# A change to a kernel

A Trainium2 kernel in raw Bass. Each change is traced through the code before it is run; then its result is given, and at the end why.

## The inputs

From the reference program:

~~~python
D_MODEL = 1024
BATCH = 1
SEQ = 256
DEPTH = 2
HEAD_DIM = 64
ATTN_SCALE = HEAD_DIM ** -0.5
ROPE_THETA = 10000.0
Q_BLOCK = 128
NEG_INF = -1e30
NORM_EPS = 1e-6
A_HEADS = D_MODEL // (4 * HEAD_DIM)
A_KV_HEADS = max(1, A_HEADS // 2)
A_WINDOW = 128
B_HEADS = D_MODEL // (4 * HEAD_DIM)
B_KV_HEADS = 1
CMP_STRIDE = 16
CMP_LEN = 2 * CMP_STRIDE
CMP_HIDDEN = 4 * HEAD_DIM
SLC_LEN = 64
SLC_TOPK = 16
NSA_WINDOW = 512
SLC_FORCED_SCORE = 1e9
C_HEAD_DIM = 128
C_HEADS = D_MODEL // (2 * C_HEAD_DIM)
CONV_WIDTH = 4
GDN_CHUNK = 64
D_FF_RAW = -(-8 * D_MODEL // 3)
D_FF = -(-D_FF_RAW // 256) * 256
A_Q = A_HEADS * HEAD_DIM
A_KV = A_KV_HEADS * HEAD_DIM
B_Q = B_HEADS * HEAD_DIM
B_KV = B_KV_HEADS * HEAD_DIM
B_GATES = 3 * B_HEADS
C_QK = C_HEADS * C_HEAD_DIM
MIX_WIDTH = A_Q + B_Q + C_QK
IN_SPLITS = (A_Q, A_KV, A_KV, B_Q, B_KV, B_KV, B_KV, B_KV, B_KV, B_KV, B_GATES, 3 * C_QK, C_QK, C_HEADS, C_HEADS)
IN_WIDTH = sum(IN_SPLITS)
N_HEADS = 16
A_HEADS_2 = 8
def setup_inputs(seed=0):
    out = dict(first_inputs(seed))
    for name, value in second_inputs(seed + 1).items():
        if name != "x":
            out[name + "_2"] = value
    return out
def setup_inputs(seed=0):
    import zlib
    import numpy as np
    out = dict(_drawn_inputs(seed))
    spreads = {}
    factors = {'attn_sinks': 5.828,
     'cmp_pe_k': 8.0,
     'cmp_pe_v': 3.861,
     'idx_k_norm_2': 3.211,
     'ffn_norm_2': 2.752,
     'conv_b_2': 2.769,
     'final_norm_2': 2.835}
    for name, (base, spread) in spreads.items():
        noise = np.random.default_rng([zlib.crc32(name.encode()), seed]).standard_normal(out[name].shape)
        drawn = base * np.exp(spread * noise) if base else spread * noise
        out[name] = jnp.asarray(drawn.astype(out[name].dtype))
    for name, factor in factors.items():
        out[name] = (out[name] * factor).astype(out[name].dtype)
    return out
~~~

## The kernel

This version passes the check below. Parts that the changes do not touch are left out, as marked.

~~~python
import concourse.bass as bass
from concourse import mybir
from contextlib import ExitStack
F32 = mybir.dt.float32
F32R = mybir.dt.float32r
ALU = mybir.AluOpType
ACT = mybir.ActivationFunctionType
AX = mybir.AxisListType
P = 128
S = 256
QT = S // P
D = 1024
# ... lines 13 to 18 left out
CH = 512
HALF = KT * CH // 2
AHEAD = 3
ADA_L = 6 * D // CH
ADA = L1 * ADA_L
ADA_FIRST = 2 * D // CH
# ... lines 25 to 39 left out
MOD_COL = 256
# ... lines 41 to 51 left out
class Chain:
    def __init__(self, eng, sem):
        self.eng, self.sem, self.n = eng, sem, 0
    def mark(self, ins):
        self.n += 1
        ins.then_inc(self.sem, 1)
# ... lines 58 to 62 left out
def hybrid_then_mixture(nc, xT, c, vec1, vec2, consts, dist, table, ada, w_mix, w_tok, w_cmp, w_out, w_gu, w_dn,
# ... lines 64 to 67 left out
    count = dict(chunk=0, event=0, tile=0)
    chunk_end = []
    ada_at = []
    KINDS = dict(columns=((2, 4), (1, 2, 3, 4)), tokens=((1, 3), (2, 3)), rows=((1, 3), (2, 3)),
                 down=((1, 2), (2,)), tail=((1,), (1,)), compress=((), ()))
    def phase(name, kinds, size=HALF):
        ph = phases[name] = dict(n0=count["chunk"], e0=count["event"], t0=count["tile"], u0=len(halves), chunks=len(kinds),
                                 at=[], kinds=kinds, tile_event=[])
# ... lines 76 to 89 left out
        count["tile"] = ph["t0"] + len(ph["tile_event"])
        ph["u1"] = len(halves)
    def ada_chunks(n):
        for _ in range(n):
            if late_ada(len(ada_at)):
                ada_at.extend([None] * (2 + ADA_FIRST))
            ada_at.append(count["chunk"])
            chunk_end.append(("sums", len(ada_at)))
            count["chunk"] += 1
    def late_ada(m):
        return ADA_L - 2 <= m < ADA_L + ADA_FIRST or m >= ADA - 2
    NEXT_ADA = (1, 1, 5, 7)
    UP, DOWN, OUT = ["columns"] * 11, ["down"] * 8, ["columns"] * 2
    ada_chunks(ADA_FIRST)
    for l in range(L1):
        phase(f"conv{l}", ["columns"] * 3)
        phase(f"tok{l}", ["rows"], KT * TOKW // 2)
# ... lines 107 to 121 left out
    phase("down1", DOWN, FT * P // 2)
    ada_at.extend([None] * 2)
    ada_alone = [m for m in range(ADA) if ada_at[m] is None]
# ... lines 125 to 130 stand in the diff
    norm_input = [None, "out0", "dn0", "out1", "dn1", None, "o0", "down0", "o1", "down1"]
    in_place = 4
    late_norms = ("dn1", "down0")
# ... lines 134 to 141 left out
    with ctx:
        def sb(name, shape):
            return ctx.enter_context(nc.sbuf_tensor(name, shape, F32))
        def sem(name):
            return ctx.enter_context(nc.semaphore(name))
# ... lines 147 to 161 left out
        mod = sb("mod", [P, L1, 48])
# ... lines 163 to 221 left out
        X = mix[:, 4:8, :].rearrange("p c (a n) -> p (c a) n", a=2)
# ... lines 223 to 226 left out
        U = view(3072, NCH, GD)
# ... lines 228 to 240 left out
        acc = view(18432, 2, CH)
        ada_late = view(19008, KT, CH)
        late_sums = pT[:, :, 0, :]
# ... lines 244 to 256 left out
        bank = ctx.enter_context(nc.psum_tensor("bank", [P, 8, 512], F32))
# ... lines 258 to 261 left out
        def vec(l, name):
            at, n = V1[name]
            return v1[:, l, at:at + n]
# ... lines 265 to 267 left out
        def const(name):
            at, n = CN[name]
            return cn[:, at:at + n]
        ident = const("ident")
        upper = const("upper")
# ... lines 273 to 286 left out
        gemm_freed = sem("gemm_freed")
# ... lines 288 to 299 left out
        acc_ready = sem("acc_ready")
        rows_ready = sem("rows_ready")
        half_copied = sem("half_copied")
# ... lines 303 to 308 stand in the diff
        std_ready = sem("std_ready")
        hn_ready = sem("hn_ready")
        h_hi_ready = sem("h_hi_ready")
# ... lines 312 to 391 left out
        LO, HI = slice(0, HD), slice(HD, P)
        def hybrid_units(l):
            us = []
            for qt in range(QT):
                qs, w = slice(qt * P, qt * P + P), P * (qt + 1)
                rows = [(0, LO), (1, LO), (0, HI), (1, HI)]
# ... lines 398 to 427 left out
        def biased_units(q0, k0, v0, groups, bset, g0, sel, step=2):
            us = []
            for g in range(groups):
                for qt in range(QT):
                    qs, w = slice(qt * P, qt * P + P), P * (qt + 1)
                    rows = [(0, LO), (1, LO), (0, HI), (1, HI)]
# ... lines 434 to 460 left out
        def _(sp):
            sp.dma_start(c_in[:, :], c).then_inc(c_loaded, 16)
            def load(n, src, size):
                if n >= SLOTS:
                    kind, value = chunk_end[n - SLOTS]
                    sp.wait_ge(gemm_ready if kind == "event" else acc_ready, value)
# ... lines 467 to 488 left out
            for l in range(L1):
# ... lines 490 to 500 left out
                for j, at in enumerate(phases[f"conv{l}"]["at"]):
                    if l == j == 0:
                        kind, value = chunk_end[at - SLOTS]
                        sp.wait_ge(acc_ready, value)
# ... lines 505 to 531 left out
            sp.wait_ge(gemm_freed, phases["first"]["t0"])
# ... lines 533 to 547 left out
        def _(pe):
            def chunk_in(n):
                pe.wait_ge(slot_in[n % SLOTS], 16 * (n // SLOTS + 1))
            def tile_free(name, j):
                t0 = phases[name]["t0"]
                if name.startswith(("tok", "in")):
                    pe.wait_ge(gemm_freed, t0 + j - 3)
                elif j >= 4:
                    pe.wait_ge(gemm_freed, t0 + j - 3)
                elif j == 0 and t0:
                    pe.wait_ge(gemm_freed, t0)
# ... lines 559 to 634 left out
            def norm_sums(n):
                for k in range(KT):
                    if n in added:
                        if 0 < k < KT - 2:
                            continue
                        if k == 0:
                            pe.wait_ge(sq_added, added.index(n) + 1)
                        else:
                            pe.wait_ge(sq_ready, sq_before[n] + k - 2)
                    elif k % 2 == 0:
                        pe.wait_ge(sq_ready, sq_before[n] + k // 2 + 1)
                    last = nc.tensor.matmul(bank[:, 7, 0:S], const("ones"), h[:, k, :],
                                            start=(k == 0), stop=(k == KT - 1))
                last.then_inc(ssq_ready, 1)
            def stream_on(count, src=cn[:, 0:CH]):
                for _ in range(count):
                    nc.tensor.matmul(bank[:, 6, :], const("ones"), src, start=True, stop=True)
            def ada_dots(m):
                chunk_in(ada_at[m])
                w = ring[:, ada_at[m] % SLOTS, :].rearrange("p (k n) -> p k n", k=KT)
                for k in range(KT):
                    rows = slice(32 * (k % 4), 32 * (k % 4) + 32)
                    last = nc.tensor.matmul(bank[rows, ada_bank(m), :], c_wide[:, k, :], w[:, k, :],
                                            start=k < 4, stop=k >= 4, tile_position=(0, 32 * (k % 4)))
                last.then_inc(rows_ready, 2)
            def half_dots(m, half):
# ... lines 661 to 666 stand in the diff
                for k in range(KT):
                    rows = slice(32 * (k % 4), 32 * (k % 4) + 32)
                    last = nc.tensor.matmul(bank[rows, 7, 0:S], c_wide[:, k, :], w[:, k, half * S:half * S + S],
                                            start=k < 4, stop=k >= 4, tile_position=(0, 32 * (k % 4)))
                last.then_inc(rows_ready, 1)
            def modulations(m0, m1):
                for m in range(m0, m1):
# ... lines 674 to 686 stand in the diff
                    pe.wait_ge(logits_done, u)
                else:
                    first = stages["hybrid0"][0] if u < stages["hybrid0"][1] else stages["hybrid1"][0]
# ... lines 690 to 694 left out
                    last = nc.tensor.matmul(bank[:, U["bank"] + s // 2, (s % 2) * S:(s % 2) * S + U["w"]],
                                            U["q"][s], U["k"][s], start=True, stop=True)
                last.then_inc(scores_ready, 1)
            def transposes(u):
# ... lines 699 to 703 left out
                for kt, n in key_tiles(u):
                    for s in range(NG):
                        last = nc.tensor.transpose(bank[0:n, 4 + kt, s * P:s * P + P],
                                                   units[u]["lg"][:, s, kt * P:kt * P + n], ident)
                last.then_inc(trans_ready, 1)
            def values(u):
                U = units[u]
# ... lines 711 to 714 left out
                for heads in U["pv"]:
                    for kt, n in tiles:
                        for lo, hi, rows, col, v in heads:
                            last = nc.tensor.matmul(
                                bank[rows, 6, col * P:(col + hi - lo) * P], v(kt), pT[0:n, u % 2, kt, lo * P:hi * P],
# ... lines 720 to 734 left out
            def rotate(l, t):
                pe.wait_ge(gemm_freed, phases[f"in{l}"]["t0"] + t + 1)
# ... lines 737 to 784 left out
            def mixing(l):
# ... lines 786 to 788 left out
                for kv in range(2):
# ... lines 790 to 792 left out
                    for k in range(CMP_PAIRS):
                        rows = slice(32 * (k % 4), 32 * (k % 4) + 32)
# ... lines 795 to 799 left out
                pe.wait_ge(gemm_freed, phases[f"out{l}"]["t0"])
# ... lines 801 to 807 left out
                for j in range(4):
                    last = nc.tensor.matmul(bank[:, 7, 16 * j:16 * j + N_CMP], cmp_part[:, j * P:j * P + P],
                                            const("pick")[:, 0:N_CMP], start=True, stop=True)
# ... lines 811 to 819 left out
                w2k = vec(l, "w2k").rearrange("p (a n) -> p a n", a=2)
                w2v = vec(l, "w2v").rearrange("p (a n) -> p a n", a=2)
# ... lines 822 to 827 left out
                for lv in range(LEVELS):
                    here, there = (0, 2) if lv % 2 == 0 else (2, 0)
                    pe.wait_ge(mb_ready, l * LEVELS + lv + 1)
                    for half in range(2):
                        if lv:
                            pe.wait_ge(x_upd, l * 2 * LEVELS + 2 * (lv - 1) + half + 1)
                        for i in range(4):
                            ch = 4 * half + i
                            last = nc.tensor.matmul(bank[:, here + half, i * P:i * P + P], MbT[:, lv % 2, ch, :],
# ... lines 837 to 847 stand in the diff
                            there = here
                        for i in range(4):
                            ch = 4 * half + i
# ... lines 851 to 862 left out
                    if lv < 6:
                        half_dots(m + lv, 1)
# ... lines 865 to 905 left out
            def out_half(l, half, k0, k1):
# ... lines 907 to 909 left out
                for m in range(2):
                    cs = slice(m * P, m * P + P)
                    if 2 * half + m == KT - 1:
                        pe.wait_ge(gemm_freed, ph["t0"] + 1)
# ... lines 914 to 918 left out
            def unsplit_chunk(name, n):
# ... lines 920 to 924 left out
                pe.wait_ge(gemm_freed, ph["t0"] - 1)
                for k in range(KT):
                    pe.wait_ge(unscaled_ready, done + k + 1)
                    for t in (2, 3, 0, 1):
                        if k == 0 and t == 1:
                            pe.wait_ge(gemm_freed, ph["t0"])
# ... lines 931 to 937 left out
            def up(name, n, m_next=None):
                ph = phases[name]
                u0, t0 = ph["u0"], ph["t0"]
                def one(j, split, free):
                    for part in range(2):
# ... lines 943 to 947 left out
                        for m in range(2):
                            if j > 1 or m == 1:
                                pe.wait_ge(gemm_freed, free + 2 * part + m)
                            channel_tile(bank[:, 2 * part + m, 0:S], w, m * P, (hi_T, h_lo)).then_inc(gemm_ready, 1)
                def chunks(first, end):
                    for j in range(first, end):
                        one(j, u0 + 2 * j + 1, t0 + 4 * j - 3)
                unsplit_chunk(name, n)
                chunks(1, 2)
                with pe.Fori(0, 1 if m_next else 2) as i:
                    for j in range(2, 2 + SLOTS):
# ... lines 959 to 967 stand in the diff
            def down(name, done):
                ph = phases[name]
# ... lines 970 to 981 left out
                            last = nc.tensor.matmul(both, wh[:, k, :], low_and_high(kk), start=False, stop=True)
                    last.then_inc(gemm_ready, 1)
# ... lines 984 to 992 stand in the diff
                next_modulation(1)
                pe.wait_ge(hidden_ready, done)
                part_sum(0, 1)
                part_sum(1, 1)
                for j in range(2, KT):
                    next_modulation(j)
                    if j >= 3:
                        pe.wait_ge(gemm_freed, ph["t0"] + j - 2)
# ... lines 1001 to 1013 left out
            modulations(0, ADA_FIRST - 2)
            stream_on(2, x[:, 0:2, :])
            ada_dots(ADA_FIRST - 1)
            modulations(ADA_FIRST - 2, ADA_FIRST)
            stream_on(4, x[:, 0:2, :])
            n = 0
            for l in range(L1):
                if l:
                    pe.wait_ge(mod_read, 4)
# ... lines 1023 to 1025 left out
                m = ADA_L * l + ADA_FIRST
# ... lines 1027 to 1031 left out
            def woven_halves(t0, h0):
                def taken(tiles):
                    pe.wait_ge(gemm_freed, t0 + tiles)
# ... lines 1035 to 1051 left out
            def out_part(l, half, k0, k1, tiles=(0, 1)):
# ... lines 1053 to 1055 left out
                for m in tiles:
                    j = 2 * half + m
                    if k0 == 0 and OUT_BANKS[j] in OUT_BANKS[:j]:
                        pe.wait_ge(gemm_freed, out["t0"] + j - OUT_BANKS[:j][::-1].index(OUT_BANKS[j]))
# ... lines 1060 to 1072 left out
                    last = nc.tensor.matmul(bank[:, 6, 0:w], const("ones"), late_squares[:, slot, 0:w],
                                            start=(slot == 0), stop=(slot == 2))
                last.then_inc(late_ssq, 1)
            def turn_rows(l, weights=False):
                pe.wait_ge(row_ready, l + 1)
                if weights:
                    pe.wait_ge(gemm_freed, phases["even"]["t0"])
# ... lines 1080 to 1083 left out
                    last = nc.tensor.matmul(bank[:, 5, qt:qt + 1], rstd[0:1, qt * P:qt * P + P], const("ones")[0:1, 0:1],
                                            start=True, stop=True)
# ... lines 1086 to 1097 left out
            def even_layer(first):
                t0, h0 = phases["first"]["t0"], phases["first"]["u0"]
# ... lines 1100 to 1162 left out
                pe.wait_ge(gemm_freed, phases["o0"]["t0"])
# ... lines 1164 to 1187 left out
            def odd_layer(first):
# ... lines 1189 to 1193 left out
                first_tiles(split_half(ph["u0"], CH // 2), (hi_T, h_lo), normalised(first))
# ... lines 1195 to 1234 left out
                pe.wait_ge(gemm_freed, out["t0"])
# ... lines 1236 to 1264 left out
        def _(act):
            ch = Chain(act, act_chain)
            def norm_squares(n, scale=None, shift=None):
# ... lines 1268 to 1272 left out
                for j in range(4):
                    if ph:
# ... lines 1275 to 1278 left out
                        if j == 3 and n in added:
                            nc.scalar.activation(std[:, 0:1], const("eps"), ACT.Sqrt)
                            for k in (KT - 2, KT - 1):
                                act.wait_ge(gemm_freed, ph["t0"] + k + 1)
                                nc.scalar.activation(h[:, k, :], x[:, k, :], ACT.Square).then_inc(sq_ready, 1)
                            continue
                        act.wait_ge(gemm_freed, ph["t0"] + 2 * j + 2)
# ... lines 1286 to 1293 left out
                act.wait_ge(ssq_ready, own_gap.index(n) + 1)
# ... lines 1295 to 1300 left out
            def norm_high(n, shift=None):
                for k in range(KT):
                    if n == 0 and k in (NORM_AHEAD, NORM_AHEAD + 2):
                        first_high(1, k // (NORM_AHEAD + 1))
                    act.wait_ge(hn_ready, KT * split_norms.index(n) + k + 1)
                    if shift is None:
                        ins = nc.scalar.activation(hi_T[:, k, :], h[:, k, :], ACT.Copy)
                    else:
                        ins = nc.scalar.activation(hi_T[:, k, :], h[:, k, :], ACT.Identity, bias=shift[:, k:k + 1])
                    ins.then_inc(h_hi_ready, 1)
            def high(u, turn=None, late_now=False):
# ... lines 1312 to 1315 left out
                if part == 0:
                    act.wait_ge(slot_in[slot], arrived if turn is None else turn * 16 + arrived)
                if u >= AHEAD:
                    used = halves[u - AHEAD * (2 if u - AHEAD in unsplit else 1)][3]
                    act.wait_ge(gemm_ready, used if turn is None else turn * (4 * SLOTS) + used)
# ... lines 1321 to 1334 left out
            def ada_rows(m):
                act.wait_ge(rows_ready, 2 * on_pe.index(m) + 2)
                if m >= 2:
                    act.wait_ge(mod_ready, m - 1)
# ... lines 1339 to 1346 stand in the diff
                act.wait_ge(gemm_ready, phases[name]["tile_event"][j])
                nc.scalar.activation(dst, src, func).then_inc(gemm_freed, 1)
            def exps(u):
# ... lines 1350 to 1357 left out
            def copy_pt(u):
                act.wait_ge(trans_ready, u + 1)
                if u >= 2:
                    act.wait_ge(pv_done, u - 1)
                for kt, m in key_tiles(u):
                    last = nc.scalar.activation(pT[0:m, u % 2, kt, :], bank[0:m, 4 + kt, :], ACT.Copy)
                last.then_inc(pt_ready, 1)
            def take_conv(l, t):
                act.wait_ge(gemm_ready, phases[f"conv{l}"]["tile_event"][t])
                nc.scalar.activation(conv_in[:, t, 3:3 + S], bank[:, t % 4, 0:S], ACT.Copy)
                nc.scalar.activation(conv[:, t, :], bank[:, t % 4, 0:S], ACT.Copy,
                                     scale=vec(l, "conv")[:, 36 + t:37 + t]).then_inc(gemm_freed, 1)
# ... lines 1370 to 1388 left out
            def input_columns(l):
# ... lines 1390 to 1408 left out
                act.wait_ge(gemm_freed, phases[f"in{l}"]["t0"])
# ... lines 1410 to 1420 left out
                nc.scalar.activation(small[:, 88:92], vec(l, "a_log"), ACT.Exp).then_inc(g_fun, 1)
# ... lines 1422 to 1425 left out
                nc.scalar.activation(small[:, 128:144], small[:, 128:144], ACT.Sqrt, bias=const("eps")).then_inc(g_fun, 1)
# ... lines 1427 to 1434 left out
            def mixing(l):
                m = ADA_L * l + ADA_FIRST
# ... lines 1437 to 1457 left out
                for lv in range(LEVELS):
# ... lines 1459 to 1461 left out
                                             four(bank[:, (2 if lv % 2 else 0) + half, :]), ACT.Copy).then_inc(t1_copied, 1)
                    if lv == LEVELS - 1:
                        late_high(l, 0, 1)
# ... lines 1465 to 1472 stand in the diff
                for half in range(2):
                    nc.scalar.activation(U[:, 4 * half:4 * half + 4, :], four(bank[:, half, :]), ACT.Copy)
                nc.scalar.activation(wT, four(bank[:, 2, :]), ACT.Copy).then_inc(u_copied, 1)
# ... lines 1476 to 1478 left out
                for cc in range(2):
# ... lines 1480 to 1484 left out
                    if cc == 0:
                        copy_pt(u0 + 7)
                    ch.wait()
                    at = slice(152 + GH * cc, 156 + GH * cc)
                    nc.scalar.activation(small[:, at], small[:, 144 + GH * cc:148 + GH * cc], ACT.Sqrt,
                                         bias=const("eps"), scale=1.0 / GD).then_inc(o_std, 1)
# ... lines 1491 to 1521 left out
            for l in range(L1):
# ... lines 1523 to 1538 left out
                def gate_chunk(j, turn=None):
# ... lines 1540 to 1544 left out
                    for b in range(2):
# ... lines 1546 to 1551 left out
                        act.wait_ge(gemm_freed, step + ph["t0"] + 4 * j + 2 * b - 2)
                        nc.scalar.activation(sg[:, b, :], bank[:, 2 * b, 0:S], ACT.Silu).then_inc(sg_ready, 1)
                        high(ph["u0"] + 2 * j + b + AHEAD, turn)
                    act.wait_ge(gemm_freed, step + ph["t0"] + 4 * j + 4)
# ... lines 1556 to 1563 left out
            def squares_and_high(l, n):
                u0 = phases[late_norms[l]]["u0"]
                for k in range(KT):
# ... lines 1567 to 1569 left out
                    act.wait_ge(hn_ready, KT * split_norms.index(n) + k + 1)
# ... lines 1571 to 1594 left out
            def tokens_taken(name, j, at, first, half):
                for qt in range(QT):
                    act.wait_ge(gemm_ready, phases[name]["tile_event"][j + qt])
                    nc.scalar.activation(vv2[:, qt, CH * half:CH * half + CH], bank[:, WOVEN[(first + j + qt) % 3], :],
                                         ACT.Copy, scale=r_column[:, qt:qt + 1]).then_inc(gemm_freed, 1)
# ... lines 1600 to 1609 left out
            def even_layer():
# ... lines 1611 to 1619 left out
                nc.scalar.activation(qk2[HI, 24, :], bank[LO, WOVEN[4 % 3], 0:S], ACT.Copy).then_inc(gemm_freed, 1)
# ... lines 1621 to 1708 left out
            for l, woven_layer in enumerate((even_layer, odd_layer)):
# ... lines 1710 to 1716 left out
                def value_chunk(j, turn=None):
                    step = 0 if turn is None else turn * (4 * SLOTS)
                    chunk = j if turn is None else turn * SLOTS + j
                    def silu(b):
                        act.wait_ge(gemm_freed, step + ph["t0"] + 4 * j + 2 * b + 2)
# ... lines 1722 to 1754 left out
        def _(dve):
            V = nc.vector
            ch = Chain(dve, dve_chain)
            def rms(n):
                dve.wait_ge(std_ready, own_gap.index(n) + 1)
# ... lines 1760 to 1767 left out
            def normalise(n, scale, shift=None):
# ... lines 1769 to 1777 left out
                for k in range(KT):
                    if n == 0 and k == 2:
                        first_low(0, 1)
                    dve.wait_ge(h_hi_ready, KT * split_norms.index(n) + k + 1)
                    if shift is None:
                        ins = V.tensor_tensor(h_lo[:, k, :], h[:, k, :], hi_T[:, k, :].bitcast(F32), ALU.subtract)
                    else:
                        ins = V.scalar_tensor_tensor(out=h_lo[:, k, :], in0=h[:, k, :], scalar=shift[:, k:k + 1],
                                                     in1=hi_T[:, k, :].bitcast(F32), op0=ALU.add, op1=ALU.subtract)
                    ins.then_inc(h_ready, 1)
# ... lines 1788 to 1791 left out
            def low(u, turn=None, late_now=False):
# ... lines 1793 to 1796 left out
                dve.wait_ge(w_hi_ready, u + 1 if turn is None else turn * (2 * SLOTS) + u + 1)
# ... lines 1798 to 1856 left out
            def evac(u):
                U = units[u]
# ... lines 1859 to 1917 left out
            def rope(l, t):
                dve.wait_ge(gemm_freed, phases[f"in{l}"]["t0"] + t + 1)
# ... lines 1920 to 1922 left out
                V.tensor_tensor(rot[:, t, :], tmp[:, 0, :], tmp[:, 1, :], ALU.add).then_inc(rope_done, 1)
                dve.wait_ge(rope_done, 7 * l + t + 1)
            def blocks(l):
                ch(V.memset(xpe[:, :, :, :], 0.0))
                dve.wait_ge(gemm_freed, phases[f"in{l}"]["t0"] + 8)
# ... lines 1928 to 1935 left out
            def convolution(l, part):
                cw = vec(l, "conv").rearrange("p (j t) -> p j t", j=4)
                dve.wait_ge(gemm_freed, phases[f"conv{l}"]["t0"] + 4 * part + 4)
                for tap in range(3):
                    if tap:
                        ch.wait()
                    for t in range(4 * part, 4 * part + 4):
                        ins = V.scalar_tensor_tensor(out=conv[:, t, :], in0=conv_in[:, t, tap:tap + S],
                                                     scalar=cw[:, tap, t:t + 1], in1=conv[:, t, :],
                                                     op0=ALU.mult, op1=ALU.add)
                        if tap == 2 and t % 4 == 3:
                            ins.then_inc(conv_ready, 1)
                        else:
                            ch.mark(ins)
            def input_columns(l):
# ... lines 1951 to 1967 left out
                V.tensor_scalar(ga, ga, 1.0, None, ALU.add).then_inc(g_arg, 1)
# ... lines 1969 to 1983 left out
                V.tensor_copy(rot[LO, 6, :], rot[HI, 5, :])
                V.tensor_copy(rot[HI, 6, :], rot[LO, 5, :]).then_inc(rope_done, 1)
# ... lines 1986 to 1991 stand in the diff
                    ps = bank[:, b, :].rearrange("p (i a n) -> p i a n", i=2, a=2)
                    ch.mark(V.tensor_tensor(MT[:, 2 * b:2 * b + 2], ps[:, :, 0, :], Dm[:, 2 * b:2 * b + 2], ALU.mult))
# ... lines 1994 to 1997 left out
                V.tensor_tensor(MbT[:, 0], MT, over(const("levels")[:, 0:P], NCH), ALU.mult).then_inc(mb_ready, 1)
                recip(u0)
# ... lines 2000 to 2005 stand in the diff
                            dve.wait_ge(mb_ready, l * LEVELS + 1)
                            dve.wait_ge(t1_ready, l * 2 * LEVELS + half + 1)
                            ps = bank[:, half, :].rearrange("p (a n) -> p a n", a=4)
                            V.tensor_tensor(X[:, hs], over(ident, 4), ps, ALU.subtract)
                            V.tensor_tensor(XT[:, hs], over(ident, 4), MbT[:, 0, hs], ALU.subtract).then_inc(x_upd, 1)
                        else:
# ... lines 2012 to 2014 left out
                            if lv < LEVELS - 1:
                                ps = bank[:, there, :].rearrange("p (a n) -> p a n", a=4)
                                V.tensor_tensor(X[:, hs], X[:, hs], ps, ALU.subtract)
# ... lines 2018 to 2052 left out
            def postponed_low(n, k):
                dve.wait_ge(h_hi_ready, KT * split_norms.index(n) + k + 1)
# ... lines 2055 to 2062 left out
            def scale_keys(t, name, tiles):
                dve.wait_ge(gemm_freed, phases[name]["t0"] + tiles)
# ... lines 2065 to 2078 left out
            def late_norm(l):
# ... lines 2080 to 2089 left out
                for k in range(KT):
                    ch.mark(V.scalar_tensor_tensor(out=x[:, k, :], in0=x[:, k, :], scalar=const("final1")[:, k:k + 1],
# ... lines 2092 to 2096 left out
            def residual(name, gate, late=None):
                ph = phases[name]
                each = 2 if ph["kinds"][0] == "down" else 1
                if each == 2:
# ... lines 2101 to 2108 stand in the diff
                    dve.wait_ge(gemm_ready, ph["tile_event"][k])
                    at = 4 + k % 3 if each == 2 else OUT_BANKS[k] if name in ("o0", "o1") else \
                        MIXED_BANKS[k] if name.startswith("out") else k % 4
                    for part in range(each):
                        ps = bank[:, at, part * S:(part + 1) * S]
                        if gate is None:
                            ins = V.tensor_tensor(x[:, k, :], x[:, k, :], ps, ALU.add)
                        else:
                            ins = V.scalar_tensor_tensor(out=x[:, k, :], in0=ps, scalar=gate[:, k:k + 1], in1=x[:, k, :],
                                                         op0=ALU.mult, op1=ALU.add)
                        if part < each - 1:
                            ch(ins)
                    ins.then_inc(gemm_freed, 1)
                    if late:
                        l, n, gain = late
                        dve.wait_ge(gemm_freed, ph["t0"] + k + 1)
# ... lines 2125 to 2131 left out
                    if norm_input.index(name) in added and k in (4, 6):
                        dve.wait_ge(sq_ready, sq_before[norm_input.index(name)] + k // 2)
                        ch(V.tensor_tensor(h[:, 0:2, :], h[:, 0:2, :], h[:, k - 2:k, :], ALU.add))
                        if k == 6:
                            V.tensor_tensor(h[:, 0, :], h[:, 0, :], h[:, 1, :], ALU.add).then_inc(sq_added, 1)
# ... lines 2137 to 2140 left out
            def highest(qt, r0, r1):
                w = P * (qt + 1)
                mask = const("causal0") if qt == 0 else const("causal1")
                if r0 == 0:
                    ch(V.tensor_tensor(work[:, 0, 0:w], score[:, qt, 0:w], mask, ALU.add))
                for r in range(r0, r1):
                    ch(V.max(max8, work[:, r % 2, 0:w]))
# ... lines 2148 to 2157 stand in the diff
                else:
                    ch(ins)
            def norm_gain(l, part):
                return V.scalar_tensor_tensor(out=gain[:, l, part, :], in0=mod[:, l, 24 * part + 8:24 * part + 16],
                                              scalar=1.0, in1=vec(l, ("norm_mix", "norm_ffn")[part]),
                                              op0=ALU.add, op1=ALU.mult)
# ... lines 2164 to 2168 left out
            for l in range(L1):
                if l:
                    ch(V.memset(conv_in[:, :, 0:3], 0.0))
                if l == 0:
                    dve.wait_ge(first_in, 16 * 3)
                    dve.wait_ge(mod_ready, ADA_FIRST)
                    modulation(0, 0, ADA_FIRST)
                    norm_gain(0, 0).then_inc(mod_read, 1)
                    dve.wait_ge(mod_read, 1)
                normalise(n, gain[:, l, 0, :], mod[:, l, 0:8])
# ... lines 2179 to 2185 stand in the diff
                residual(f"out{l}", mod[:, l, 16:24])
                normalise(n + 1, gain[:, l, 1, :], mod[:, l, 24:32])
                ph = phases[f"gu{l}"]
                def gate_chunk(j, turn=None):
                    step = 0 if turn is None else turn * (4 * SLOTS)
                    tiles = 0 if turn is None else turn * (2 * SLOTS)
                    first = turn is None and j == 0
# ... lines 2193 to 2195 left out
                    for b in range(2):
                        dve.wait_ge(sg_ready, tiles + FT * l + 2 * j + b + 1)
                        if first:
                            dve.wait_ge(tile_scaled, 4 * l + 2 * b + 2)
                            V.scalar_tensor_tensor(out=act_T[:, b, :], in0=bank[:, WIDE_BANK + 2 * b + 1, 0:S],
                                                   scalar=shift_sums[:, 2 * b + 1:2 * b + 2], in1=sg[:, b, :],
                                                   op0=ALU.add, op1=ALU.mult).then_inc(gemm_freed, 2)
                            continue
                        dve.wait_ge(gemm_ready, step + ph["e0"] + 4 * j + 2 * b + 2)
                        at = 2 * j + b if turn is None else turn * (2 * SLOTS) + 2 * j + b
                        at = slice(at, at + 1) if turn is None else bass.ds(at, 1)
                        V.tensor_tensor(act_T[:, at, :], sg[:, b, :].rearrange("p (a n) -> p a n", a=1),
                                        bank[:, 2 * b + 1, 0:S].rearrange("p (a n) -> p a n", a=1), ALU.mult)\
                            .then_inc(gemm_freed, 2)
                        low(ph["u0"] + 2 * j + b + AHEAD, turn)
                    if first:
                        low(ph["u0"] + 1 + AHEAD)
                    hidden_low(j if turn is None else turn * SLOTS + j,
                               (0 if turn is None else turn * SLOTS) + 11 * l + j + 1)
                gate_chunk(0)
# ... lines 2216 to 2224 stand in the diff
                    ch(V.tensor_tensor(both_gains, const("final1"), vec_b(0, "norm_attn"), ALU.mult))
                residual(f"dn{l}", mod[:, l, 40:48], (0, n + 3, both_gains) if l == L1 - 1 else None)
                n += 2
            def index_sums(i):
                g, qt, w = i // QT, i % QT, P * (i % QT + 1)
                dve.wait_ge(ix_relu, i + 1)
                for s in range(NG):
                    col = wi[:, qt, NG * g + s:NG * g + s + 1]
                    src = rel[:, i % 2, s, 0:w]
                    if g == 0 and s == 0:
                        ins = V.tensor_scalar(score[:, qt, 0:w], src, col, None, ALU.mult)
                    else:
                        ins = V.scalar_tensor_tensor(out=score[:, qt, 0:w], in0=src, scalar=col,
                                                     in1=score[:, qt, 0:w], op0=ALU.mult, op1=ALU.add)
                    if s == NG - 1:
                        ins.then_inc(ix_acc, 1)
                        dve.wait_ge(ix_acc, i + 1)
                    else:
                        ch(ins)
            def even_layer():
# ... lines 2245 to 2247 left out
                dve.wait_ge(gemm_freed, phases["even"]["t0"])
# ... lines 2249 to 2255 left out
                V.scalar_tensor_tensor(out=qk2[:, 24, :], in0=qk2[:, 24, :], scalar=const("knorm"), in1=r_first,
# ... lines 2257 to 2366 left out
            for l, woven_layer in enumerate((even_layer, odd_layer)):
# ... lines 2368 to 2373 left out
                def value_chunk(j, turn=None):
# ... lines 2375 to 2383 left out
                    for b in range(2):
                        dve.wait_ge(cv_ready, tiles + FT * l + 2 * j + b + 1)
                        for tap in (1, 0):
                            shift = 2 - tap
                            for half in range(2):
# ... lines 2389 to 2392 left out
                                V.scalar_tensor_tensor(out=cv[:, b, half, shift:S], in0=bank[:, bank0 + 2 * b + half, 0:S - shift],
                                                       scalar=cw[:, tap, at], in1=cv[:, b, half, shift:S],
                                                       op0=ALU.mult, op1=ALU.add)\
                                    .then_inc(tap_done if tap else gemm_freed, 1)
                        if not first:
                            low(ph["u0"] + 2 * j + b + AHEAD, turn)
                    for b in range(2):
                        dve.wait_ge(sg_ready, tiles + FT * (L1 + l) + 2 * j + b + 1)
                        dve.wait_ge(gemm_freed, step + ph["t0"] + 4 * j + 2 * b + 2)
# ... lines 2402 to 2405 left out
                    hidden_low(j if turn is None else turn * SLOTS + j,
                               (0 if turn is None else turn * SLOTS) + 11 * (L1 + l) + j + 1)
# ... lines 2408 to 2415 left out
            normalise_into(n, const("final2"), h, h_ready)
        @block.gpsimd
        def _(pool):
            ch = Chain(pool, pool_chain)
            G = nc.gpsimd
            def probabilities(u):
# ... lines 2422 to 2424 left out
                ins = G.tensor_tensor(out, out, along(rec[:, b, :], w), ALU.mult)
                if U.get("valid") is not None:
                    ch(ins)
                    ins = G.tensor_tensor(out, out, U["valid"], ALU.mult)
                ins.then_inc(probs_ready, 1)
# ... lines 2430 to 2436 left out
            def weigh(m, half, m_next):
                k0 = KT // 2 * half
                out = late_sums[:, m % 2, :]
                pool.wait_ge(late_in[half], 16 * (ada_alone.index(m) + 1))
                for k in range(k0, k0 + KT // 2):
                    ch.mark(G.tensor_tensor(ada_late[:, k:k + 1, :], ada_late[:, k:k + 1, :],
# ... lines 2443 to 2449 stand in the diff
                    if k < KT - 1:
                        ch(last)
                if half:
                    last.then_inc(acc_ready, 1)
                    pool.wait_ge(acc_ready, m + 1)
                if m_next is not None:
                    load_half(m_next, half)
            pool.wait_ge(c_ready, 1)
            for l in range(L1):
                if l == 0:
                    pool.wait_ge(consts_in, 16 * 2)
                pool.wait_ge(gemm_freed, phases[f"in{l}"]["t0"] + 10)
                z4 = z.rearrange("p c (h n) -> p (c h) n", h=GH)
                G.tensor_tensor(z4, z4, over(vec(l, "gnorm"), NCH), ALU.mult).then_inc(z_scaled, 1)
                u0 = stages[f"hybrid{l}"][0]
                for lv in range(LEVELS):
                    probabilities(u0 + lv)
                    if lv + 1 < LEVELS:
# ... lines 2468 to 2471 left out
                        lm = const("levels")[:, (lv + 1) * P:(lv + 2) * P]
# ... lines 2473 to 2475 left out
                chunks = ada_alone[(2 + ADA_FIRST) * l:(2 + ADA_FIRST) * (l + 1)]
                for half in range(2):
                    load_half(chunks[0], half)
                for m, m_next in zip(chunks, chunks[1:] + [None]):
                    for half in range(2):
                        weigh(m, half, m_next)
# ... lines 2482 to 2567 left out
    parts.update(final1=cols(a["final_norm"]), final2=cols(a["final_norm_2"]),
                 knorm=np.concatenate([knorm, knorm])[:, None])
# ... lines 2570 to 2604 left out
~~~

## The check

Each version is built for the chip and then run in the instruction-level simulator with its race detector on. The run must end, and the outputs must be finite and agree with the reference within bounds. A version can fail by a data race, a semaphore race, a deadlock, NaN or inf, wrong values, a read of memory that it has not written, or a refusal by the build. The simulator fills memory that was never written with NaN and refuses most reads of bytes that still belong to an earlier tile.

## Change 1, to the kernel above

~~~diff
--- before.py
+++ after.py
@@ -125,6 +125,10 @@
     on_pe = [m for m in range(ADA) if ada_at[m] is not None]
     def halves_before(m):
         return 6 * (m // ADA_L) + m % ADA_L - ADA_FIRST
+    def turn_bank(m):
+        if ada_at[m] is not None or m % 2 == 0:
+            return 7
+        return 3 if ADA_L <= m < ADA_L + ADA_FIRST else 6
     def ada_bank(m):
         return m + 2
     late = [u for l in range(L1) for u in range(phases[f"out{l}"]["u0"], phases[f"out{l}"]["u0"] + AHEAD)]
@@ -303,6 +307,8 @@
         mod_ready = sem("mod_ready")
         late_in = [sem(f"late_in{half}") for half in range(2)]
         mod_read = sem("mod_read")
+        mod_turned = sem("mod_turned")
+        mod_added = sem("mod_added")
         sq_ready = sem("sq_ready")
         sq_added = sem("sq_added")
         ssq_ready = sem("ssq_ready")
@@ -661,6 +667,8 @@
                 if half == 0:
                     chunk_in(ada_at[m])
                     pe.wait_ge(acc_ready, m)
+                    if m > ADA_FIRST:
+                        pe.wait_ge(mod_added, m - ADA_FIRST)
                 else:
                     pe.wait_ge(half_copied, halves_before(m) + 1)
                 w = ring[:, ada_at[m] % SLOTS, :].rearrange("p (k n) -> p k n", k=KT)
@@ -674,13 +682,17 @@
                     pe.wait_ge(acc_ready, m + 1)
                     for t in range(4):
                         at = MOD_COL + 4 * m + t
-                        if ada_at[m] is not None:
-                            sums_m, ones = acc[:, m % 2, :], const("pick")[:, 0:1]
-                        else:
-                            sums_m, ones = late_sums[:, m % 2, :], const("ones")[:, 0:1]
-                        last = nc.tensor.matmul(bank[:, 7, at:at + 1], sums_m[:, t * P:t * P + P], ones,
+                        last = nc.tensor.matmul(bank[:, 7, at:at + 1], acc[:, m % 2, t * P:t * P + P], const("pick")[:, 0:1],
                                                 start=True, stop=True)
                     last.then_inc(mod_ready, 1)
+            def turn(m):
+                pe.wait_ge(acc_ready, m + 1)
+                if m > ADA_FIRST:
+                    pe.wait_ge(mod_added, m - ADA_FIRST - (0 if ada_at[m] is not None else m % 2))
+                sums_m = acc[:, m % 2, :] if ada_at[m] is not None else late_sums[:, m % 2, :]
+                for t in range(4):
+                    last = nc.tensor.transpose(bank[:, turn_bank(m), t * P:t * P + P], sums_m[:, t * P:t * P + P], ident)
+                last.then_inc(mod_turned, 1)
             def scores(u):
                 U = units[u]
                 if U["bank"] == 2:
@@ -837,11 +849,10 @@
                                                     X[:, ch, :] if lv else ident, start=True, stop=True)
                         last.then_inc(t1_ready, 1)
                     if lv:
-                        modulations(m + lv - 1, m + lv)
-                    if lv < 6:
-                        half_dots(m + lv, 0)
+                        turn(m + lv - 1)
                     if lv < LEVELS - 1:
                         transposes(u0 + lv)
+                        half_dots(m + lv, 0)
                     for half in range(2 if lv else 0):
                         pe.wait_ge(t1_copied, l * 2 * (LEVELS - 1) + 2 * (lv - 1) + half + 1)
                         if half:
@@ -959,9 +970,9 @@
                         one(j, i * (2 * SLOTS) + u0 + 2 * j + 1, i * (4 * SLOTS) + t0 + 4 * j - 3)
                 if m_next:
                     chunks(5, 6)
-                    modulations(m_next - 1, m_next)
+                    turn(m_next - 1)
                     chunks(6, 9)
-                    modulations(m_next, m_next + 1)
+                    turn(m_next)
                     chunks(9, 11)
                 else:
                     chunks(8, 11)
@@ -984,9 +995,9 @@
                 def next_modulation(j):
                     if name == "dn0" and j in NEXT_ADA:
                         m = ADA_L + NEXT_ADA.index(j)
-                        if m == ADA_L:
-                            pe.wait_ge(mod_read, 2)
-                        modulations(m, m + NEXT_ADA.count(j))
+                        pe.wait_ge(gemm_freed, ph["t0"])
+                        for late_m in range(m, m + NEXT_ADA.count(j)):
+                            turn(late_m)
                 pe.wait_ge(hidden_ready, done - 5)
                 part_sum(0, 0)
                 part_sum(1, 0)
@@ -1339,8 +1350,10 @@
                 nc.scalar.activation(acc[:, m % 2, :], bank[:, ada_bank(m), :], ACT.Copy).then_inc(acc_ready, 1)
             def ada_half(m, half):
                 act.wait_ge(rows_ready, 2 * on_pe.index(m) + half + 1)
-                if half == 0:
+                if half == 0 and m < ADA_FIRST + 2:
                     act.wait_ge(mod_ready, m - 1)
+                elif half == 0:
+                    act.wait_ge(mod_turned, m - 1 - ADA_FIRST)
                 nc.scalar.activation(acc[:, m % 2, half * S:half * S + S], bank[:, 7, 0:S], ACT.Copy)\
                     .then_inc(acc_ready if half else half_copied, 1)
             def take(name, j, dst, src, func=ACT.Copy):
@@ -1465,8 +1478,8 @@
                         exps(u0 + lv + 1)
                         copy_pt(u0 + lv)
                         break
+                    copy_pt(u0 + lv)
                     ada_half(m + lv, 0)
-                    copy_pt(u0 + lv)
                     ada_half(m + lv, 1)
                     exps(u0 + lv + 1)
                 act.wait_ge(u_ready, l + 1)
@@ -1986,6 +1999,7 @@
                 decayed(l)
             def mixing(l):
                 u0 = stages[f"hybrid{l}"][0]
+                m = ADA_L * l + ADA_FIRST
                 logits(u0)
                 for b in range(4):
                     dve.wait_ge(kq_ready, 4 * l + b + 1)
@@ -2000,6 +2014,8 @@
                 logits(u0 + 1)
                 for lv in range(LEVELS):
                     there = 0 if lv % 2 else 2
+                    if lv:
+                        turned_sum(m + lv - 1)
                     for half in range(2):
                         hs = slice(4 * half, 4 * half + 4)
                         if lv == 0:
@@ -2101,8 +2117,11 @@
                     low(ph["u0"] + AHEAD)
                     low(ph["u0"] + 1 + AHEAD)
                 for k in range(KT):
+                    if name == "dn0" and k in NEXT_ADA:
+                        m = ADA_L + NEXT_ADA.index(k)
+                        for late_m in range(m, m + NEXT_ADA.count(k)):
+                            turned_sum(late_m)
                     if name == "dn0" and k == KT - 1:
-                        dve.wait_ge(mod_ready, ADA_L + ADA_FIRST)
                         modulation(1, 0, ADA_FIRST)
                         norm_gain(1, 0).then_inc(mod_read, 2)
                         dve.wait_ge(mod_read, 4)
@@ -2148,10 +2167,23 @@
                     ch(V.match_replace(work[:, (r + 1) % 2, 0:w], max8, work[:, r % 2, 0:w], -3e38))
                 if r1 == 8:
                     ch(V.tensor_scalar(selm[:, qt, 0:w], work[:, 0, 0:w], -2e38, NEG, ALU.is_gt, ALU.mult))
+            def turned_sum(m):
+                dve.wait_ge(mod_turned, m - ADA_FIRST + 1)
+                at = 4 * (m % ADA_L)
+                rows = bank[:, turn_bank(m), :].rearrange("p (t g n) -> p t g n", t=4, g=4)
+                if ada_at[m] is not None:
+                    V.tensor_reduce(out=mod[:, m // ADA_L, at:at + 4], in_=rows[:, :, :, 0], op=ALU.add, axis=AX.X)\
+                        .then_inc(mod_added, 1)
+                else:
+                    V.tensor_reduce(out=mod[:, m // ADA_L, at:at + 4], in_=rows, op=ALU.add, axis=AX.XY)\
+                        .then_inc(mod_added, 1)
             def modulation(l, m0, m1, read=None):
-                at = MOD_COL + 4 * ADA_L * l
-                ins = V.tensor_tensor(mod[:, l, 4 * m0:4 * m1], bank[:, 7, at + 4 * m0:at + 4 * m1],
-                                      vec(l, "ada_b")[:, 4 * m0:4 * m1], ALU.add)
+                out, sums_m = mod[:, l, 4 * m0:4 * m1], mod[:, l, 4 * m0:4 * m1]
+                if l == m0 == 0:
+                    sums_m = bank[:, 7, MOD_COL:MOD_COL + 4 * m1]
+                else:
+                    dve.wait_ge(mod_added, ADA_L * l + m1 - ADA_FIRST)
+                ins = V.tensor_tensor(out, sums_m, vec(l, "ada_b")[:, 4 * m0:4 * m1], ALU.add)
                 if read:
                     ins.then_inc(read, 1)
                     dve.wait_ge(read, 2 + 3 * l)
@@ -2179,7 +2211,6 @@
                 m = ADA_L * l + ADA_FIRST
                 input_columns(l)
                 mixing(l)
-                dve.wait_ge(mod_ready, m + 6)
                 modulation(l, ADA_FIRST, ADA_L - 2)
                 ch(norm_gain(l, 1))
                 dve.wait_ge(w_lo_ready, phases[f"out{l}"]["u0"] + AHEAD)
@@ -2216,9 +2247,11 @@
                 with dve.Fori(0, 2) as i:
                     for j in range(1, 1 + SLOTS):
                         gate_chunk(j, i)
+                turned_sum(m + 6)
                 for j in range(1 + 2 * SLOTS, 11):
                     gate_chunk(j)
-                dve.wait_ge(mod_ready, m + 8)
+                    if j == 8:
+                        turned_sum(m + 7)
                 modulation(l, ADA_L - 2, ADA_L, mod_read)
                 if l == L1 - 1:
                     dve.wait_ge(vec2_in, 16)
@@ -2443,7 +2476,7 @@
                                             along(c_silu[:, k:k + 1], CH), ALU.mult))
                 ch.wait()
                 if half == 0:
-                    pool.wait_ge(mod_ready, m - 1)
+                    pool.wait_ge(mod_turned, m - 1 - ADA_FIRST)
                     ch(G.tensor_tensor(out, ada_late[:, 0, :], ada_late[:, 1, :], ALU.add))
                 for k in range(max(k0, 2), k0 + KT // 2):
                     last = G.tensor_tensor(out, out, ada_late[:, k, :], ALU.add)
~~~

### Trace

1. Hunks in order.
- `turn_bank(m)`: 7 for PE chunks and even m, 3 for odd m in 12..15, otherwise 6.
- New semaphores `mod_turned`, `mod_added`.
- `half_dots` half 0: extra wait on `mod_added`.
- `modulations` loses its late branch; new `turn(m)` does four transposes into one bank.
- PE mixing: `turn(m + lv - 1)` replaces modulations; half 0 moves behind `transposes`.
- `up`: `turn(m_next - 1)`, `turn(m_next)`.
- `down`: waits `gemm_freed` at t0, then turns; the `mod_read` wait goes.
- ACT: `ada_half` waits `mod_turned` from m=6; `copy_pt` moves ahead of half 0.
- DVE: `turned_sum` in mixing, in residual dn0 and in the gate chunks; `modulation` reads `mod`; three `mod_ready` waits go.
- Pool: `weigh` waits `mod_turned`.

2. Constants. ADA_L = 6*1024/512 = 12, ADA_FIRST = 4, L1 = 2, ADA = 24. `late_ada` holds for 10..15, 22 and 23, so `ada_alone` is those eight. ACT breaks at lv = LEVELS-1 while PE runs `if lv < 6: half_dots(m + lv, 1)`; six chunks, 4..9, give LEVELS = 7. Half 0 under `lv < LEVELS - 1` therefore covers the same six trips as half 1.

3. Is the arithmetic the same? `transpose` puts `sums_m[q, t*128+p]` at bank column t*128+q, partition p. For PE chunks the old product picked rows with `pick`; the dots are written at row groups 0, 32, 64, 96, and `rows[:, :, :, 0]` takes columns 0, 32, 64, 96 of each t. Reducing X gives [P,4]. Late chunks need all 128 rows, and AX.XY over (g, n) sums 4*32 = 128. The output is `mod[:, m // 12, at:at+4]`, at = 4*(m%12): m=23 gives 44:48 of 48. VectorE may read PSUM and write SBUF; one transpose set is 512 fp32, exactly one bank. The form is the same as the existing `nc.tensor.transpose(..., ident)` calls on fp32.

4. Does `turn` overwrite bank 7 too early in mixing? Trip lv=1, l=0: `turn(4)` waits acc_ready 5, so ACT has copied both halves. It erases columns 256..271 of the first four sums; DVE read those in `modulation(0, 0, 4)` before the first normalise, on which all later tiles depend. Trip lv=2: `half_dots(5, 0)` was issued in lv=1 after waiting mod_added 1, which is `turned_sum(4)`. Trip lv=6: `turn(9)` waits mod_added 5, meaning sums 4..8. For l=1, `half_dots(16, 0)` waits mod_added 12; sums 4..15 number 12. Each PE write follows the DVE read, so this place holds.

5. Can mixing block? DVE at lv waits `mod_turned` m+lv-4 from `turn(m+lv-1)`. PE reaches it after the t1 matmuls of lv, which need x_upd of lv-1, given by DVE earlier. `turn` needs acc_ready from ACT's `ada_half(.., 1)` of lv-1. ACT now does `copy_pt(u0+lv)` first, and PE now issues `transposes` first, so the two orders agree. PE half 0 of lv waits DVE's sum, placed at the head of DVE's lv. DVE's tail of lv-1 (logits) lies in lines left out; nothing printed shows it needing PE's work beyond half 0 of lv. No cycle appears.

6. Does ACT overwrite `acc` early? m=4 and 5 wait mod_ready 3 and 4, which the first four modulations supply. m=6 waits mod_turned 1, `turn(4)`, the last reader of slot 0. m=16 waits 11, turns 4..14, already issued. Supplied each time.

7. Pool slots. `weigh(10, 0)` waits mod_turned 5 (`turn(8)`, PE lv=5), the same point of PE order as the old mod_ready 9. m=12 waits 7 = turns 4..10, the last reader of slot 0. m=13 waits 8 = `turn(11)`. m=22 waits 17 = turns 4..20. These match the old values less four.

8. `up`. SLOTS is 3, since the loop covers 2..4 before `chunks(5, 6)`. `turn(10)` waits mod_added 6 and uses bank 7, where norm 1's sums were read before scaled tiles could be freed. `turn(11)` waits 11-4-1 = 6 and uses bank 6. DVE sums 10 after gate chunks up to 6 and 11 after chunk 8; PE has issued chunks up to 5 and up to 8 by those turns and needs nothing from the sums to go on. No cycle. Bank 6 is next written by `down` tile j=2 (4 + k%3), after `pe.wait_ge(hidden_ready, done)`, which DVE posts after chunk 10, behind `turned_sum(11)`. The next bank-7 write, `turn(12)`, waits mod_added 8. For l=1 the same runs with 22 and 23, DVE's m+6 and m+7.

9. `down` dn0, NEXT_ADA = (1,1,5,7). j=1: turns 12 (bank 7, mod_added 8) and 13 (bank 3, mod_added 8). Bank 3 last held an up tile, and `gemm_freed` at t0 says all up tiles were read. j=5: `turn(14)` waits 10, given by DVE at k=1. j=7: `turn(15)` waits 15-4-1 = 10, and bank 3's reader was sum 13, the tenth. DVE k=7 sums 15, then `modulation(1, 0, 4)` waits 12+4-4 = 12. DVE frees tile k-1 before each sum and PE is never behind by more than its own tile. No block.

10. After dn0, could norm 2's `norm_sums` hit bank 7 while sum 14 reads, or conv1 hit bank 3 while sum 15 reads? PE at l=1 does `pe.wait_ge(mod_read, 4)`. Increments are 1, 1 and 2, the last from `norm_gain(1, 0)` after sum 15. That orders both, even with the old `mod_read` 2 wait gone.

11. Same-engine read after write on `mod`. The Trainium skill's VectorE page warns that DRAIN does not make this safe without a semaphore. `modulation` waits mod_added 12l+m1-4: values 6, 8, 12, 18, 20. Sums done by then number 6, 8, 12, 18, 20. In-place elementwise add is aligned one to one. The later gain reads still follow the existing `ch` or `mod_read` waits.

12. Leftover `mod_ready` waits above 4 would hang, as it now stops at 4. The printed ones are m-1 for m ≤ 5, `ada_rows` and ADA_FIRST; the larger ones were removed. `mod_turned` has only PE increments and `mod_added` only DVE increments, so no wait can be met by a mixed set.

13. The riskiest new access is the whole-bank transpose into bank 7, shared with half dots and norm sums; the `mod_added` waits and `mod_read` 4 close it. Unseen DVE and PE lines in mixing leave a small deadlock or race risk. The forecast is a pass.

Verdict before the run: it passes the check (chance of passing: 84 in 100).

### Result

The version passed the check. It also gave the right result on a Trainium2 chip.

## Why change 1 passed

A near version failed with a data race:

~~~text
PsumBankConflict: PSUM bank conflict (core 0): PE WRITE(bank) and the earlier DVE READ(bank) both use PSUM bank 3, partitions 0-31, and nothing orders them: the earlier instruction is DVE instruction #323 and engine PE is only synchronized with DVE instructions through #322.
Prior Instruction I-14683 : DVE TensorTensor out=[dt.float32@arena_set+5376:[[23104, 128], [1, 256]]] in=[dt.float32@sg_set+256:[[512, 128], [1, 256]], dt.float32@bank_set+1536:[[4096, 128], [1, 256]]] op=AluOpType.mult  update:S[gemm_freed]+=2
[cut]
~~~

From that version to this one:

~~~diff
--- before.py
+++ after.py
@@ -996,4 +996,5 @@
                     if name == "dn0" and j in NEXT_ADA:
                         m = ADA_L + NEXT_ADA.index(j)
+                        pe.wait_ge(gemm_freed, ph["t0"])
                         for late_m in range(m, m + NEXT_ADA.count(j)):
                             turn(late_m)
~~~

The tightest place is `turn(13)` in `dn0`. `turn_bank(13)` is 3, and `up` puts tile `m` of each `part` in `bank[:, 2 * part + m, 0:S]`, so bank 3 holds the last tile of a chunk (`part` 1, `m` 1). DVE reads it in the product that ends `.then_inc(gemm_freed, 2)`.

The turn's own waits do not cover that read. `mod_added` 8 means sums 4 to 11, and `turned_sum(11)` comes after gate chunk 8, before chunks 9 and 10. `next_modulation(1)` also stands before `pe.wait_ge(hidden_ready, done)`, and the old `mod_read` 2 wait is gone.

`pe.wait_ge(gemm_freed, ph["t0"])` closes it: every tile before `down` must have been freed, including the last bank 3 product.

The near version lacks only this line. Its message names a PE write against DVE instruction #323, a `mult` reading `bank_set+1536`, which is 3 * 512, with `gemm_freed` += 2, and PE synchronised only through #322. That is the last up product; the PE writer is likely `turn(13)`. The rule, that two engines on one bank and quadrant need an order, is in the message and on the Trainium skill's PSUM page. `turn(15)` reuses bank 3 after `mod_added` 10, which is sum 13.

The trace in hindsight. The forecast was right. Step 9 decided it: it assigned turn 13 to bank 3 and closed the up-tile read with `gemm_freed` at t0, the line missing from the near version. It did not work out that `mod_added` 8 stops before chunks 9 and 10, and step 13 ranked bank 7 as riskier. Recounted: LEVELS 7, waits 6, 8, 12, 18 and 20, and the slot waits 5, 7, 8 and 17 all hold. Step 5 rested on left-out DVE lines, and step 8's remark that norm 1's bank 7 sums had been read rested on unprinted ones. The result settles both doubts in the simulator; the correct chip run is separate evidence.

To carry over. When a change moves an intermediate into a PSUM bank that matmul tiles also use, check that the PE waits for the last other-engine read of that bank. A counter that advances chunks earlier, or a wait placed after the write, does not cover it.
